# A change to a kernel

A Trainium2 kernel in raw Bass. Each change is traced through the code before it is run; then its result is given, and at the end why.

## The inputs

From the reference program:

~~~python
D_MODEL = 2048
BATCH = 1
SEQ = 256
DEPTH = 1
CHUNK = 64
HEAD_DIM = 128
N_HEADS_A = 8
N_HEADS_B = 8
WIDTH_A = N_HEADS_A * HEAD_DIM
WIDTH_B = N_HEADS_B * HEAD_DIM
MIX_WIDTH = WIDTH_A + WIDTH_B
LEFT_CHUNKS = 8
BAND = (LEFT_CHUNKS + 1) * CHUNK
MAX_REL = 128
IDX_HEADS = 16
IDX_DIM = 64
TOPK_MAX = 256
Q_BLOCK = 128
ROPE_THETA = 500000.0
ROPE_FRACTION = 4
PEER_HEADS = 8
PEER_KEYS = 128
PEER_EXPERTS = PEER_KEYS * PEER_KEYS
PEER_QDIM = 256
PEER_TOPK = 16
PEER_BLOCK = 128
PLE_DIM = 256
IN_PROJ_WIDTH = 3 * WIDTH_A + 3 * WIDTH_B + IDX_HEADS * IDX_DIM + IDX_DIM + IDX_HEADS
EPS = 1e-6
kernel_name = "hybrid_chunk_relpos_dsa_peer_block"
_drawn_inputs = setup_inputs
def setup_inputs(seed: int = 0) -> dict:
    key = jax.random.key(seed)
    ks = jax.random.split(key, 20)
    f32 = jnp.float32
    def nrm(k, shape, scale):
        return jax.random.normal(k, shape, f32) * scale
    def gain(k, shape):
        return 1.0 + 0.01 * jax.random.normal(k, shape, f32)
    x = jax.random.normal(ks[0], (BATCH, SEQ, D_MODEL), f32)
    p = jax.random.normal(ks[1], (DEPTH, BATCH, SEQ, PLE_DIM), f32)
    offset = jax.random.randint(ks[2], (BATCH, 1), 0, 1024, dtype=jnp.int32)
    positions = offset + jnp.arange(SEQ, dtype=jnp.int32)[None, :]
    return {
        "x": x,
        "p": p,
        "positions": positions,
        "norm_mix": gain(ks[3], (DEPTH, D_MODEL)),
        "w_in": nrm(ks[4], (DEPTH, D_MODEL, IN_PROJ_WIDTH), D_MODEL ** -0.5),
        "qk_norm_a": gain(ks[5], (DEPTH, 2, HEAD_DIM)),
        "qk_norm_b": gain(ks[6], (DEPTH, 2, HEAD_DIM)),
        "rel_bias": nrm(ks[7], (DEPTH, N_HEADS_A, 2 * MAX_REL + 1), 0.1),
        "w_out": nrm(ks[8], (DEPTH, MIX_WIDTH, D_MODEL), MIX_WIDTH ** -0.5),
        "norm_ffn": gain(ks[9], (DEPTH, D_MODEL)),
        "peer_query": nrm(ks[10], (DEPTH, D_MODEL, PEER_HEADS * PEER_QDIM), D_MODEL ** -0.5),
        "peer_sub_keys": nrm(ks[11], (DEPTH, 2, PEER_KEYS, PEER_QDIM // 2), (PEER_QDIM // 2) ** -0.5),
        "peer_u": nrm(ks[12], (DEPTH, PEER_EXPERTS, D_MODEL), D_MODEL ** -0.5),
        "peer_v": nrm(ks[13], (DEPTH, PEER_EXPERTS, D_MODEL), PEER_HEADS ** -0.5),
        "norm_ple": gain(ks[14], (DEPTH, D_MODEL)),
        "ple_gate": nrm(ks[15], (DEPTH, D_MODEL, D_MODEL), D_MODEL ** -0.5),
        "ple_proj": nrm(ks[16], (DEPTH, PLE_DIM, D_MODEL), PLE_DIM ** -0.5),
    }
def setup_inputs(seed=0):
    import zlib
    import numpy as np
    out = dict(_drawn_inputs(seed))
    spreads = {}
    factors = {'qk_norm_a': 8.0,
     'qk_norm_b': 7.147,
     'rel_bias': 3.004,
     'norm_ffn': 3.433,
     'norm_ple': 8.0}
    for name, (base, spread) in spreads.items():
        noise = np.random.default_rng([zlib.crc32(name.encode()), seed]).standard_normal(out[name].shape)
        drawn = base * np.exp(spread * noise) if base else spread * noise
        out[name] = __import__('jax').numpy.asarray(drawn.astype(out[name].dtype))
    for name, factor in factors.items():
        out[name] = (out[name] * factor).astype(out[name].dtype)
    return out
~~~

## The kernel

This version passes the check below. Parts that the changes do not touch are left out, as marked.

~~~python
from contextlib import ExitStack
import numpy as np
import concourse.bass as bass
from concourse import mybir
F32 = mybir.dt.float32
F32R = mybir.dt.float32r
U32 = mybir.dt.uint32
I32 = mybir.dt.int32
ALU = mybir.AluOpType
ACT = mybir.ActivationFunctionType
AX = mybir.AxisListType
P = 128
T = 256
TT = T // P
D = 2048
KC = D // P
HD = 128
HALF = 1024
ROUND = 8
RAW, HI, LO = 4, 4, 2
NH = 16
IH, IDIM = 16, 64
CH = 64
TOPK = 64
PH, PN, PK = 8, 128, 16
NE1 = 128
EPS = 1e-6
THETA = 500000.0
# ... lines 29 to 35 stand in the diff
B_PLAIN = B_SMALL + N_SMALL
B_QK = B_PLAIN + N_PLAIN
B_OUT = B_QK + N_QK
# ... lines 39 to 44 left out
AHEAD = HI - 1
# ... lines 46 to 49 left out
class Tally:
    def __init__(self, eng, sem):
        self.eng, self.sem = eng, sem
        self.total, self.i, self.per, self.k = 0, None, 0, 0
    def enter(self, i, per):
        self.i, self.per, self.k = i, per, 0
    def leave(self, n):
        assert self.k == self.per, (self.k, self.per)
        self.total += n * self.per
        self.i = None
    def mark(self, ins):
        ins.then_inc(self.sem, 1)
        if self.i is None:
            self.total += 1
            return self.total
        self.k += 1
        return self.i * self.per + (self.total + self.k)
    def now(self):
        return self.total if self.i is None else self.i * self.per + (self.total + self.k)
    def seq(self, ins):
        self.eng.wait_ge(self.sem, self.mark(ins))
def layer_kernel(nc, xT, pT, pos, norms, head_gains, bias_a, subkeys,
                 w_small, w_plain, w_qk, w_out, w_query, w_u, w_v, w_proj, w_gate, out):
    ctx = ExitStack()
    with ctx:
        def sb(name, shape, dt=F32):
            return ctx.enter_context(nc.sbuf_tensor(name, shape, dt))
        def sem(name):
            return ctx.enter_context(nc.semaphore(name))
        big = sb("big", [P, NE1 * T])
        X1 = sb("x_hi", [P, KC, T], F32R)
        X2 = sb("x_lo", [P, KC, T], F32R)
        WR = sb("w_raw", [P, RAW, HALF])
        WL = sb("w_lo", [P, LO, HALF], F32R)
        IOTA = sb("iota_row", [P, P])
        WH = sb("w_hi", [P, HI, HALF], F32R)
# ... lines 86 to 93 left out
        MISC = sb("misc", [P, 24])
        TOK2 = MISC[:, 22:24]
        RSTD1 = MISC[:, 0:2]
        SSC = MISC[:, 2:4]
# ... lines 98 to 100 left out
        def view(off, *shape, dt=None):
            n = int(np.prod(shape))
            v = big[:, off:off + n]
            if dt is not None:
                v = v.bitcast(dt)
            if len(shape) == 2:
                v = v.rearrange("p (a b) -> p a b", b=shape[1])
            elif len(shape) == 3:
                v = v.rearrange("p (a b c) -> p a b c", b=shape[1], c=shape[2])
            return v
        XT = view(24576, KC, T)
        SQ0 = view(28672, 4, HALF)
# ... lines 113 to 119 stand in the diff
        ANGK = view(14660, TT, 16)
        ANGA = view(14692, TT, 16)
        COS = view(14724, TT, 16)
        SIN = view(14756, TT, 16)
        COS8 = view(14788, TT, 8)
        SIN8 = view(14804, TT, 8)
# ... lines 126 to 140 left out
        T8 = ctx.enter_context(nc.sbuf_tensor("top8", [P, 8], F32))
        HT = view(0, KC, T)
# ... lines 143 to 147 left out
        SC = view(21760, 2, PN)
        SC2 = view(22016, 2, PN)
        V16 = view(22272, 2, PK)
        I16U = view(22304, 2, PK, dt=U32)
# ... lines 152 to 154 left out
        C16 = view(22432, PK)
        CIU = view(22448, PK, dt=U32)
        CAND = view(22528, PK, PK)
        CAND2 = view(22784, PK * PK)
        OH = view(23040, PK, PK)
# ... lines 160 to 166 stand in the diff
        h_scratch = nc.dram_tensor("h_scratch", (P, KC, T), F32, kind="Internal").ap()
        raw_ready = [sem(f"raw_ready{s}") for s in range(RAW)]
        hi_ready = sem("hi_ready")
        lo_ready = sem("lo_ready")
        pe_done = sem("pe_done")
# ... lines 172 to 178 left out
        x2_ready = sem("x2_ready")
        sq_ready = sem("sq_ready")
        sqsum_ready = sem("sqsum_ready")
        ss_mm = sem("ss_mm")
        ssc_ready = sem("ssc_ready")
        rstd_ready = sem("rstd_ready")
# ... lines 185 to 187 left out
        xblk_evac = sem("xblk_evac")
        angles_ready = sem("angles_ready")
        trig_ready = sem("trig_ready")
        qi_roped = sem("qi_roped")
        qk_normed = sem("qk_normed")
        it_mm, it_ready = sem("it_mm"), sem("it_ready")
        lg_mm, relu_ready, acc_done = sem("lg_mm"), sem("relu_ready"), sem("acc_done")
# ... lines 195 to 201 stand in the diff
        h_stored = sem("h_stored")
        subk_loaded = sem("subk_loaded")
        sk_mm, sall_ready = sem("sk_mm"), sem("sall_ready")
# ... lines 205 to 218 left out
        sq4_ready = sem("sq4_ready")
# ... lines 220 to 222 left out
        act_own, dve_own, pool_own = sem("act_own"), sem("dve_own"), sem("pool_own")
# ... lines 224 to 227 left out
        def _(sp):
            def load(slot, src, width):
                sp.dma_start(WR[:, slot % RAW, 0:width], src).then_inc(raw_ready[slot % RAW], 16)
            def stream(base, w, n, first=0):
                def tile(i, s):
                    sp.wait_ge(lo_ready, i * ROUND + (base + s + 1 - RAW))
                    load(s, w[bass.ds(i * ROUND + s, 1), :, :].rearrange("a p n -> p (a n)"), HALF)
                for s in range(first, ROUND if first else 0):
                    tile(0, s)
                with sp.Fori(1 if first else 0, n // ROUND) as i:
                    for s in range(ROUND):
                        tile(i, s)
            sp.dma_start(GAIN[:, :, :], norms).then_inc(norms_loaded, 16)
            for q in range(4):
                sp.dma_start(XT[:, 4 * q:4 * q + 4, :], xT[:, 4 * q:4 * q + 4, :]).then_inc(x_loaded[q], 16)
                for j in (2 * q, 2 * q + 1):
                    sp.dma_start(WR[:, q, (j % 2) * 2 * SMALL:(j % 2 + 1) * 2 * SMALL], w_small[j]).then_inc(raw_ready[q], 16)
            sp.dma_start(POSI, pos).then_inc(pos_loaded, 16)
            sp.dma_start(HG, head_gains).then_inc(hg_loaded, 16)
# ... lines 247 to 259 stand in the diff
            sp.wait_ge(h_ready, KC)
            sp.dma_start(h_scratch, HT).then_inc(h_stored, 16)
            stream(B_QUERY, w_query, N_QUERY, RAW)
            stream(B_U, w_u, N_U)
            def stream_v(first, end):
                with sp.Fori(first, end) as i:
                    for s in range(ROUND):
                        sp.wait_ge(lo_ready, i * ROUND + (B_V + s + 1 - RAW))
# ... lines 268 to 270 left out
            sp.wait_ge(c2_ready, 40)
            sp.wait_ge(h_stored, 16)
            sp.dma_start(HT, h_scratch).then_inc(ht_back, 16)
            sp.dma_start(PTIN, pT).then_inc(p_loaded, 16)
            stream_v(16, N_V // ROUND)
            for s in range(ROUND):
                sp.wait_ge(lo_ready, B_PROJ + s + 1 - RAW)
# ... lines 278 to 280 left out
            for k in (4, 8, 12, 14, 15, 16):
                sp.wait_ge(hout_ready, k)
                sp.dma_start(out[:, done:k, :], HT[:, done:k, :]).then_inc(out_stored, 16)
# ... lines 284 to 286 left out
        def _(pool):
# ... lines 288 to 323 left out
            for g in range(4):
# ... lines 325 to 330 left out
                ins = nc.gpsimd.tensor_tensor(q3, q3, HG[:, g, :].unsqueeze(1).broadcast_to([P, TT * 8, HD]), ALU.mult)
# ... lines 332 to 346 left out
            pool.nop().then_inc(sq_done, 1)
# ... lines 348 to 350 left out
            pool.wait_ge(x2_ready, 2 * KC)
            nc.gpsimd.tensor_tensor(HT, HT, RSTDB[:, :].unsqueeze(1).broadcast_to([P, KC, T]), ALU.mult).then_inc(hn_ready, 1)
            nc.gpsimd.memset(big[:, 24576:NE1 * T], 1.0).then_inc(ones_ready, 1)
            def onehots(pair):
                nc.gpsimd.tensor_copy(TOK2, TOKT[:, 1, bass.ds(pair * 2, 2)])
                pool.drain()
# ... lines 357 to 361 left out
            for pair in range(4):
# ... lines 363 to 366 left out
                nc.gpsimd.memset(big[:, o:o + part], 1.0).then_inc(ones_ready, 1)
            with pool.Fori(4, T // 2) as i:
                pool.wait_ge(g_mm, i)
                onehots(i)
# ... lines 371 to 377 stand in the diff
            own = Tally(act, act_own)
            def hi(s, n, width):
                act.wait_ge(raw_ready[s % RAW], wave(n, s % RAW))
                if not (isinstance(n, int) and n < HI):
                    act.wait_ge(pe_done, n + (1 - HI))
                nc.scalar.activation(WH[:, s % HI, 0:width], WR[:, s % RAW, 0:width], ACT.Copy).then_inc(hi_ready, 1)
            def wave(n, s):
                return 16 * (n // RAW + 1) if isinstance(n, int) else (n - s) * (16 // RAW) + 16
            def small(j):
                return WR[:, j // 2, (j % 2) * 2 * SMALL:(j % 2 + 1) * 2 * SMALL]
            act.wait_ge(norms_loaded, 16)
            for j in range(8):
                for k in (2 * j, 2 * j + 1):
                    if k % 4 == 0:
                        act.wait_ge(x_loaded[k // 4], 16)
                    nc.scalar.activation(X1[:, k, :], XT[:, k, :], ACT.Copy, scale=GAIN[:, 0, k:k + 1]).then_inc(x1_ready, 1)
                act.wait_ge(raw_ready[j // 2], 32)
                if j >= HI:
                    act.wait_ge(pe_done, j + 1 - HI)
                nc.scalar.activation(WH[:, j % HI, 0:2 * SMALL], small(j), ACT.Copy).then_inc(hi_ready, 1)
                if j % 2 == 1:
                    q = j // 2
                    nc.scalar.activation(SQ0[:, q, :], XT[:, 4 * q:4 * q + 4, :].rearrange("p a b -> p (a b)"),
                                         ACT.Square).then_inc(sq_ready, 1)
# ... lines 402 to 438 stand in the diff
                act.wait_ge(it_mm, pr + 2)
                if pr >= 2:
                    act.wait_ge(lg_mm, 2 * (pr - 1))
                nc.scalar.activation(QIT[:, pr % 2, :], ps[5 - pr % 2][:, 0:T], ACT.Copy).then_inc(it_ready, 1)
            def index_relu(h):
                act.wait_ge(lg_mm, h + 1)
                if h >= 2:
# ... lines 446 to 452 stand in the diff
                        h = u - AHEAD - 1
# ... lines 454 to 472 stand in the diff
                    s = j % 2
                    act.wait_ge(s_ready, j + 1)
# ... lines 475 to 480 left out
                if t < NH:
                    act.wait_ge(qk_tr, t + 1)
# ... lines 483 to 488 stand in the diff
                    if j >= 2:
                        act.wait_ge(o_mm, j - 1)
                    nc.scalar.activation(PT_[:, j % 2, :], ps[4 * (j % 2) + 2][:, 0:384], ACT.Copy).then_inc(pt_ready, 1)
                j = t - 4
# ... lines 493 to 499 stand in the diff
            for k in range(KC):
                act.wait_ge(h_ready, k + 1)
                nc.scalar.activation(X1[:, k, :], HT[:, k, :], ACT.Copy, scale=GAIN[:, 1, k:k + 1]).then_inc(x1_ready, 1)
            def s_evac(i, m):
                act.wait_ge(sk_mm, i * 4 + (m + 1))
                nc.scalar.activation(
                    SALL[:, :, bass.ds(i * 4 + m, 1), :].rearrange("p t a n -> p t (a n)"),
                    ps[4 + m][:, 0:T].rearrange("p (t n) -> p t n", t=TT), ACT.Copy).then_inc(sall_ready, 1)
            for u in range(AHEAD, ROUND + AHEAD):
                hi(u % ROUND, B_QUERY + u, HALF)
                if u == 6:
                    act.wait_ge(bc_mm, 1)
                    nc.scalar.activation(RSTDB[:, :], ps[7][:, 0:T], ACT.Copy).then_inc(rstdb_ready, 1)
# ... lines 513 to 520 left out
            act.wait_ge(pe_done, B_U)
            for k in range(KC):
                nc.scalar.activation(X1[:, k, :], HT[:, k, :], ACT.Copy, scale=GAIN[:, 1, k:k + 1]).then_inc(x1_ready, 1)
# ... lines 524 to 591 left out
        def _(dve):
            own = Tally(dve, dve_own)
            def lo(s, n, width):
                dve.wait_ge(hi_ready, n + 1)
                if not (isinstance(n, int) and n < LO):
                    dve.wait_ge(pe_done, n + (1 - LO))
                nc.vector.tensor_tensor(WL[:, s % LO, 0:width], WR[:, s % RAW, 0:width], WH[:, s % HI, 0:width].bitcast(F32),
                                        ALU.subtract).then_inc(lo_ready, 1)
            dve.wait_ge(norms_loaded, 16)
            for j in range(8):
                for k in (2 * j, 2 * j + 1):
                    dve.wait_ge(x1_ready, k + 1)
                    nc.vector.scalar_tensor_tensor(out=X2[:, k, :], in0=XT[:, k, :], scalar=GAIN[:, 0, k:k + 1],
                                                   in1=X1[:, k, :].bitcast(F32), op0=ALU.mult,
                                                   op1=ALU.subtract).then_inc(x2_ready, 1)
                dve.wait_ge(hi_ready, j + 1)
                if j >= LO:
                    dve.wait_ge(pe_done, j + 1 - LO)
                nc.vector.tensor_tensor(WL[:, j % LO, 0:2 * SMALL], WR[:, j // 2, (j % 2) * 2 * SMALL:(j % 2 + 1) * 2 * SMALL],
                                        WH[:, j % HI, 0:2 * SMALL].bitcast(F32), ALU.subtract).then_inc(lo_ready, 1)
            sq = SQ0.rearrange("p a b -> p (a b)")
            dve.wait_ge(sq_ready, 4)
            own.seq(nc.vector.tensor_tensor(sq[:, 0:2048], sq[:, 0:2048], sq[:, 2048:4096], ALU.add))
            lo(0, B_PLAIN, HALF)
            for w in (1024, 512):
                own.seq(nc.vector.tensor_tensor(sq[:, 0:w], sq[:, 0:w], sq[:, w:2 * w], ALU.add))
            nc.vector.tensor_tensor(sq[:, 0:256], sq[:, 0:256], sq[:, 256:512], ALU.add).then_inc(sqsum_ready, 1)
            dve.wait_ge(pos_loaded, 16)
            own.seq(nc.vector.tensor_copy(POSF, POSI))
            freq = np.float32(1.0) / np.power(np.float32(THETA), np.arange(16, dtype=np.float32) / np.float32(16))
# ... lines 622 to 624 left out
            dve.wait_ge(dve_own, own.total)
# ... lines 626 to 632 left out
            for c in (c1, c2, c3):
                own.seq(nc.vector.scalar_tensor_tensor(out=ANG, in0=ANGK, scalar=-c, in1=ANG, op0=ALU.mult, op1=ALU.add))
            lim = float(np.float32(3.1415925))
            own.seq(nc.vector.tensor_scalar(ANG, ANG, lim, -lim, ALU.min, ALU.max))
            own.seq(nc.vector.tensor_scalar(ANGK, ANG, -1.0, None, ALU.mult))
            own.seq(nc.vector.tensor_tensor(ANGA, ANG, ANGK, ALU.max))
            nc.vector.tensor_scalar(ANGA, ANGA, -1.0, float(np.pi / 2), ALU.mult, ALU.add).then_inc(angles_ready, 1)
            dve.wait_ge(ss_mm, 1)
            nc.vector.tensor_copy(SSC, ps[4][:, 0:2]).then_inc(ssc_ready, 1)
            with dve.Fori(0, N_PLAIN // ROUND) as i:
                for u in range(1, ROUND + 1):
                    lo(u % ROUND, i * ROUND + (B_PLAIN + u), HALF)
            dve.wait_ge(bias_loaded, 16)
            own.mark(nc.vector.memset(BIAS[0:CH, :, 64:128], NEG))
            own.mark(nc.vector.memset(BIAS[0:CH, :, 320:384], NEG))
            own.mark(nc.vector.memset(SCORE, 0.0))
            dve.wait_ge(dve_own, own.total)
            def index_add(h):
# ... lines 651 to 657 left out
                dve.nop().then_inc(acc_done, 1)
# ... lines 659 to 672 left out
                topk_round(r)
            own.seq(nc.vector.tensor_scalar(MASKB, SCORE, 0.5 * TAKEN, NEG, ALU.is_gt, ALU.mult))
# ... lines 675 to 680 stand in the diff
                    s = j % 2
                    dve.wait_ge(exp_ready, 2 * (j + 1))
                    own.seq(nc.vector.reciprocal(SMX[:, s, 2:4], SMX[:, s, 2:4]))
                    nc.vector.tensor_scalar(PR_[:, s, 0:128], PR_[:, s, 0:128], SMX[:, s, 2:3], None, ALU.mult)
                    nc.vector.tensor_scalar(PR_[:, s, 128:384], PR_[:, s, 128:384], SMX[:, s, 3:4], None,
                                            ALU.mult).then_inc(p_ready, 1)
                j = t - 1
                if 0 <= j < NH:
# ... lines 689 to 696 left out
                    nc.vector.tensor_reduce(SMX[:, s, 1:2], S_[:, s, 128:384], AX.X, ALU.max, negate=True).then_inc(s_ready, 1)
                j = t - 5
                if 0 <= j < NH:
# ... lines 700 to 719 stand in the diff
                dve.wait_ge(rstd_ready, which)
                for tt in range(TT):
                    ins = nc.vector.tensor_scalar(TMP[:, 0, tt * P:(tt + 1) * P], IDENT[:, :], RSC[:, tt:tt + 1], None, ALU.mult)
                ins.then_inc(diag_ready, 1)
            def q_evac(i, m):
                dve.wait_ge(pe_done, i * ROUND + (B_QUERY + 2 * m + 2))
                nc.vector.tensor_tensor(QT[:, m, :], ps[m][:, 0:T], RSTDB[:, :], ALU.mult).then_inc(q_ready, 1)
            for u in range(1, ROUND + 1):
                lo(u % ROUND, B_QUERY + u, HALF)
                if u == 2:
                    dve.wait_ge(ss_mm, 2)
                    nc.vector.tensor_copy(SSC, ps[6][:, 0:2]).then_inc(ssc_ready, 1)
# ... lines 732 to 739 left out
            with dve.Fori(1, N_QUERY // ROUND) as i:
                for u in range(1, ROUND + 1):
                    lo(u % ROUND, i * ROUND + (B_QUERY + u), HALF)
                    if u % 2 == 0:
                        m = u // 2 - 1
# ... lines 745 to 780 stand in the diff
                    own.seq(nc.vector.tensor_reduce(big[:, bass.ds(i * PK + (23552 + 256 * w), PK)], OH, AX.X, ALU.add))
            ROUTE_STEPS = 13
            for k in range(KC):
# ... lines 784 to 786 left out
            dve.wait_ge(dve_own, own.total)
            dve.wait_ge(sall_ready, 2 * PH)
            with dve.Fori(0, 16) as i:
# ... lines 790 to 797 stand in the diff
                    dve.wait_ge(g_mm, pair)
                for q in range(2):
                    ins = nc.vector.tensor_scalar(OHA[:, q, :], IOTA[:, :], TOKT[:, 0, bass.ds(pair * 2 + q, 1)],
                                                  TOKT[:, 2, bass.ds(pair * 2 + q, 1)], ALU.is_equal, ALU.mult)
                ins.then_inc(oha_ready, 1)
            dve.nop().then_inc(graw_ready, 1)
            for u in range(1, ROUND + 1):
                lo(u % ROUND, 16 * ROUND + B_U + u, HALF)
                if u == 1:
# ... lines 807 to 810 left out
                    nc.vector.tensor_tensor(g3, g3, GSUM.unsqueeze(2).broadcast_to([P, TT * PH, PK]), ALU.mult).then_inc(tok_ready, 1)
# ... lines 812 to 816 left out
            def apply_gates(group, bank):
                dve.wait_ge(g_mm, group * 2 + 2)
                c = big[:, :].rearrange("p (e t) -> p t e", t=T)[:, bass.ds(group * 4, 4), :]
                nc.vector.tensor_tensor(c, ps[bank][:, :].rearrange("p (q e) -> p q e", q=4), c, ALU.mult).then_inc(g_done, 1)
# ... lines 821 to 901 left out
        def _(pe):
            mm = nc.tensor.matmul
            def x_half(s, n, width, kk0, banks, cols, chunk_waits=False):
                pe.wait_ge(hi_ready, n + 1)
                for part in (1, 2):
                    w = WH[:, s % HI, :] if part == 1 else WL[:, s % LO, :]
                    if part == 2:
                        pe.wait_ge(lo_ready, n + 1)
                    for kk in range(2):
                        k = kk0 + kk
                        if chunk_waits and part == 1:
                            pe.wait_ge(x2_ready, k + 1)
                        for tt in range(TT):
                            for xpart in ((X1, X2) if part == 1 else (X1,)):
                                ins = mm(ps[banks + tt][:, 0:cols], xpart[:, k, tt * P:(tt + 1) * P],
                                         w[:, kk * cols:(kk + 1) * cols],
                                         start=(k == 0 and part == 1 and xpart is X1),
                                         stop=(k == KC - 1 and part == 2))
                ins.then_inc(pe_done, 1)
# ... lines 921 to 927 stand in the diff
                        ins = mm(ps[4][:, tt:tt + 1], SQ0[:, 0, tt * P:(tt + 1) * P], ONES[:, 0:1], start=True, stop=True)
                    ins.then_inc(ss_mm, 1)
            def block_pair(i, base, first_block, after=None):
                for b in range(2):
                    if isinstance(i, int):
                        need = first_block + b - 1
                        if need > 0:
                            pe.wait_ge(xblk_evac, need)
                    else:
                        pe.wait_ge(xblk_evac, i * 2 + (first_block + b - 1))
# ... lines 938 to 947 left out
            ins.then_inc(it_mm, 1)
            def qi_transpose(pr):
# ... lines 950 to 956 left out
                ins.then_inc(it_mm, 1)
            def index_head(h):
# ... lines 959 to 966 left out
                if h % 2 == 0 and pr + 1 < IH // 2:
                    qi_transpose(pr + 1)
            qi_transpose(0)
# ... lines 970 to 976 stand in the diff
                    if t % 8 == 0:
                        pe.wait_ge(qk_normed, 2 + t // 4)
                    if t >= 2:
                        pe.wait_ge(qkt_ready, t - 1)
                    g0, hh = (0, t) if t < 8 else (2, t - 8)
                    for g in range(2):
                        for tt in range(TT):
                            off = O_QK + 2048 * (g0 + g) + tt * 1024 + hh * HD
                            ins = nc.tensor.transpose(ps[4 * (t % 2)][:, (2 * g + tt) * P:(2 * g + tt + 1) * P],
# ... lines 986 to 991 stand in the diff
                    if j >= 2:
                        pe.wait_ge(pt_ready, j - 1)
# ... lines 994 to 997 left out
                if 0 <= j < NH:
                    s = j % 2
                    pe.wait_ge(qkt_ready, j + 1)
                    if j >= 2:
                        pe.wait_ge(s_ready, j - 1)
# ... lines 1003 to 1006 left out
                if 0 <= j < NH:
                    s = j % 2
                    v = V_[0] if j < 8 else V_[8]
                    hh = j % 8
                    pe.wait_ge(pt_ready, j + 1)
                    if j >= 2:
                        pe.wait_ge(o2_ready, j - 1)
# ... lines 1014 to 1044 stand in the diff
                ins.then_inc(ss_mm, 1)
            def spread(which):
                pe.wait_ge(diag_ready, which)
                mm(ps[7][:, 0:T], ONES[:, :], TMP[:, 0, :], start=True, stop=True).then_inc(bc_mm, 1)
# ... lines 1049 to 1054 left out
            for m in range(4):
                pe.wait_ge(h_ready, KC - 3 + m)
# ... lines 1057 to 1110 left out
            def v_units(i, peeled):
                for m in range(4):
                    pe.wait_ge(c2_ready, i * 4 + (m + 1))
                    for hf in range(2):
# ... lines 1115 to 1117 left out
                        for j in range(8):
                            k = 8 * hf + j
                            dst = ps[k // 2][:, (k % 2) * T:(k % 2 + 1) * T]
                            mm(dst, WH[:, s % HI, j * P:(j + 1) * P], X1[:, m, :],
                               start=(peeled and m == 0 and k % 2 == 0), stop=False, skip_group_check=True)
                            mm(dst, WH[:, s % HI, j * P:(j + 1) * P], X2[:, m, :], start=False, stop=False,
                               skip_group_check=True)
# ... lines 1125 to 1135 left out
            for u in range(ROUND):
# ... lines 1137 to 1141 left out
                pe.wait_ge(lo_ready, n + 1)
# ... lines 1143 to 1149 left out
                ins.then_inc(pe_done, 1)
            for m in range(16):
                if m < 4:
                    pe.wait_ge(proj_evac, 5 + m)
                else:
                    pe.wait_ge(gtmp_ready, m - 3)
# ... lines 1156 to 1166 stand in the diff
def kernel(x, p, positions, norm_mix, w_in, qk_norm_a, qk_norm_b, rel_bias, w_out, norm_ffn, peer_query,
           peer_sub_keys, peer_u, peer_v, norm_ple, ple_gate, ple_proj):
    import concourse.bacc as bacc
    from concourse.bass_utils import run_bass_kernel_spmd as run
    c = np.ascontiguousarray
    x, p, positions, w_in, w_out = (np.asarray(a) for a in (x, p, positions, w_in, w_out))
    w = w_in[0]
    A = 1024
    qa, ka, va, qb, kb, vb = (w[:, j * A:(j + 1) * A] for j in range(6))
    qi, ki, wi = w[:, 6 * A:7 * A], w[:, 7 * A:7 * A + IDIM], w[:, 7 * A + IDIM:]
    def chunks(a):
        return c(a.reshape(-1, P, a.shape[1]).transpose(1, 0, 2))
    def blocks(parts):
        a = np.concatenate(parts, axis=1).reshape(8, 2, P, -1, 512)
        return c(a.transpose(3, 0, 2, 1, 4).reshape(-1, P, HALF))
# ... lines 1182 to 1188 stand in the diff
    arrays = {
        "xT": chunks(x[0].T),
        "pT": chunks(p[0, 0].T),
# ... lines 1192 to 1194 left out
                                        (P, 4, HD))),
        "bias_a": c(np.asarray(rel_bias)[0][:, dist].transpose(1, 0, 2)),
        "subkeys": c(np.asarray(peer_sub_keys)[0].transpose(2, 0, 1)),
# ... lines 1198 to 1204 stand in the diff
        "w_proj": c(np.asarray(ple_proj)[0].reshape(2, P, 8, 2, P).transpose(2, 1, 3, 0, 4).reshape(8, P, 512)),
        "w_gate": units(ple_gate[0]),
    }
# ... lines 1208 to 1213 left out
~~~

## The check

Each version is built for the chip and then run in the instruction-level simulator with its race detector on. The run must end, and the outputs must be finite and agree with the reference within bounds. A version can fail by a data race, a semaphore race, a deadlock, NaN or inf, wrong values, a read of memory that it has not written, or a refusal by the build. The simulator fills memory that was never written with NaN and refuses most reads of bytes that still belong to an earlier tile.

## Change 1, to the kernel above

~~~diff
--- before.py
+++ after.py
@@ -29,7 +29,8 @@
 SCALE = float(HD) ** -0.5
 NEG = -1.0e30
 TAKEN = -3.0e38
-SMALL = 144
+SMALL = 256
+KIW = 2 * IDIM + IH
 N_SMALL, N_PLAIN, N_QK = 8, 48, 64
 N_OUT, N_QUERY, N_U, N_V, N_PROJ, N_GATE = 32, 32, 256, 256, 8, 32
 B_SMALL = 0
@@ -113,7 +114,7 @@
         O_QI, O_VB, O_VA, O_QK, O_KI = 0, 2048, 4096, 6144, 14336
         QI = view(O_QI, TT, IH, IDIM)
         V_ = {8: view(O_VB, TT, HALF), 0: view(O_VA, TT, HALF)}
-        KI = view(O_KI, TT, SMALL)
+        KI = view(O_KI, TT, KIW)
         POSI = view(14624, TT, dt=I32)
         POSF = view(14626, TT)
         ANG = view(14628, TT, 16)
@@ -160,7 +161,7 @@
         TOK = view(23552, 3, TT * PH * PK)
         IOTA16 = view(24320, PK)
         GSUM = view(24336, TT * PH)
-        SQ4 = view(10240, KC, T)
+        SQ4 = view(10240, 4, T)
         PROJ = view(4608, KC, T)
         PTIN = view(9728, 2, T)
         ps = [ctx.enter_context(nc.psum_tensor(f"bank{b}", [P, 512], F32)) for b in range(8)]
@@ -195,7 +196,7 @@
         qk_tr, qkt_ready = sem("qk_tr"), sem("qkt_ready")
         s_mm, s_ready, exp_ready, p_ready = sem("s_mm"), sem("s_ready"), sem("exp_ready"), sem("p_ready")
         pt_tr, pt_ready, o_mm, o1_ready, o2_ready = (sem(n) for n in ("pt_tr", "pt_ready", "o_mm", "o1_ready", "o2_ready"))
-        ht_loaded = sem("ht_loaded")
+        ht_loaded = [sem(f"ht_loaded{q}") for q in range(2)]
         h_ready = sem("h_ready")
         q_ready = sem("q_ready")
         sq_done = sem("sq_done")
@@ -247,13 +248,16 @@
             sp.dma_start(BIAS, bias_a).then_inc(bias_loaded, 16)
             stream(B_PLAIN, w_plain, N_PLAIN)
             stream(B_QK, w_qk, N_QK)
-            for s in range(RAW):
+            for s in range(6):
                 sp.wait_ge(lo_ready, B_OUT + s + 1 - RAW)
                 load(s, w_out[s], HALF)
+                if s == RAW - 1:
+                    sp.wait_ge(it_mm, 1 + IH // 2)
+                    sp.dma_start(HT[:, 0:8, :], xT[:, 0:8, :]).then_inc(ht_loaded[0], 16)
             sp.wait_ge(o_mm, NH)
-            sp.dma_start(HT, xT).then_inc(ht_loaded, 16)
+            sp.dma_start(HT[:, 8:16, :], xT[:, 8:16, :]).then_inc(ht_loaded[1], 16)
             sp.dma_start(SUBK, subkeys).then_inc(subk_loaded, 16)
-            stream(B_OUT, w_out, N_OUT, RAW)
+            stream(B_OUT, w_out, N_OUT, 6)
             for s in range(RAW):
                 sp.wait_ge(lo_ready, B_QUERY + s + 1 - RAW)
                 load(s, w_query[s], HALF)
@@ -371,7 +375,12 @@
             for b in range(KC // 2):
                 pool.wait_ge(h3_ready, b + 1)
                 h = HT[:, 2 * b:2 * b + 2, :]
-                nc.gpsimd.tensor_tensor(SQ4[:, 2 * b:2 * b + 2, :], h, h, ALU.mult).then_inc(sq4_ready, 1)
+                if b == 0:
+                    own.seq(nc.gpsimd.tensor_tensor(SQ4[:, 0:2, :], h, h, ALU.mult))
+                else:
+                    own.seq(nc.gpsimd.tensor_tensor(SQ4[:, 2:4, :], h, h, ALU.mult))
+                    own.seq(nc.gpsimd.tensor_tensor(SQ4[:, 0:2, :], SQ4[:, 0:2, :], SQ4[:, 2:4, :], ALU.add))
+            pool.nop().then_inc(sq4_ready, 1)
             inv_rms(3)
         @block.scalar
         def _(act):
@@ -402,37 +411,42 @@
             hi(0, B_PLAIN, HALF)
             hi(1, B_PLAIN + 1, HALF)
             hi(2, B_PLAIN + 2, HALF)
-            act.wait_ge(angles_ready, 1)
-            own.mark(nc.scalar.activation(SIN, ANG, ACT.Sin))
-            own.mark(nc.scalar.activation(COS, ANGA, ACT.Sin))
-            act.wait_ge(act_own, own.total)
-            nc.scalar.activation(COS8, COS[:, :, 0:16:2], ACT.Copy).then_inc(trig_ready, 1)
-            nc.scalar.activation(SIN8, SIN[:, :, 0:16:2], ACT.Copy).then_inc(trig_ready, 1)
-            act.nop().then_inc(trig_ready, 1)
-            act.wait_ge(rstd_ready, 1)
-            act.wait_ge(pe_done, B_PLAIN)
-            for tt in range(TT):
-                ins = nc.scalar.activation(KI[:, tt, :], ps[2 + tt][:, 0:SMALL], ACT.Copy, scale=RSTD1[:, tt:tt + 1])
-            ins.then_inc(xblk_evac, 1)
-            def evac_block(n_end, bank, dst, squares=None):
+            def evac_block(n_end, bank, dst, squares=None, tiles=(0, 1)):
                 act.wait_ge(pe_done, n_end)
                 if squares is not None:
                     act.wait_ge(act_own, own.now())
-                for tt in range(TT):
+                for tt in tiles:
                     if squares is not None:
                         for hh in range(4):
                             own.mark(nc.scalar.activation(SQJ[:, 4 * tt + hh, :], ps[bank + tt][:, hh * HD:(hh + 1) * HD], ACT.Square,
                                                  scale=RSTD1[:, tt:tt + 1], accum_out=squares(tt, hh)))
                     ins = nc.scalar.activation(dst(tt), ps[bank + tt][:, :], ACT.Copy, scale=RSTD1[:, tt:tt + 1])
-                ins.then_inc(xblk_evac, 1)
+                if tiles[-1] == TT - 1:
+                    ins.then_inc(xblk_evac, 1)
             SQJ = view(28672, 8, HD)
-            with act.Fori(0, 3) as i:
+            def plain_blocks(i, first=False):
                 for u in range(AHEAD, 16 + AHEAD):
                     hi(u % ROUND, i * 16 + (B_PLAIN + u), HALF)
+                    if first and u == 5:
+                        act.wait_ge(rstd_ready, 1)
+                        for tt in range(TT):
+                            ins = nc.scalar.activation(KI[:, tt, :], ps[2 + tt][:, 0:KIW], ACT.Copy, scale=RSTD1[:, tt:tt + 1])
+                        ins.then_inc(xblk_evac, 1)
+                    if first and u == 7:
+                        act.wait_ge(angles_ready, 1)
+                        own.mark(nc.scalar.activation(SIN, ANG, ACT.Sin))
+                        own.mark(nc.scalar.activation(COS, ANGA, ACT.Sin))
+                        act.wait_ge(act_own, own.total)
+                        nc.scalar.activation(COS8, COS[:, :, 0:16:2], ACT.Copy).then_inc(trig_ready, 1)
+                        nc.scalar.activation(SIN8, SIN[:, :, 0:16:2], ACT.Copy).then_inc(trig_ready, 1)
+                        act.nop().then_inc(trig_ready, 1)
                     if u % 8 == AHEAD - 1:
                         b = u // 8 - 1
                         evac_block(i * 16 + (B_PLAIN + 8 * (b + 1)), 2 * b,
                                    lambda tt: big[:, bass.ds(i * 2048 + (tt * 1024 + b * 512), 512)])
+            plain_blocks(0, first=True)
+            with act.Fori(1, 3) as i:
+                plain_blocks(i)
             act.wait_ge(it_mm, 1)
             nc.scalar.activation(KIT, ps[4][:, 0:T], ACT.Copy).then_inc(it_ready, 1)
             def qi_evac(pr):
@@ -446,7 +460,11 @@
                     act.wait_ge(acc_done, h - 1)
                 nc.scalar.activation(RELU[:, h % 2, :], ps[6 + h % 2][:, 0:384], ACT.Relu,
                                      scale=float(IDIM) ** -0.5 * float(IH) ** -0.5).then_inc(relu_ready, 1)
-            def qk_blocks(i, index=False):
+            def qk_evac(i, b, tiles=(0, 1)):
+                evac_block(i * 16 + (B_QK + 8 * (b + 1)), 2 * b,
+                           lambda tt: big[:, bass.ds(i * 2048 + (O_QK + tt * 1024 + b * 512), 512)],
+                           lambda tt, hh: big[:, bass.ds(i * 16 + (15616 + tt * 8 + b * 4 + hh), 1)], tiles)
+            def qk_blocks(i, index=False, last=False):
                 for u in range(AHEAD, 16 + AHEAD):
                     hi(u % ROUND, i * 16 + (B_QK + u), HALF)
                     if index and u > AHEAD:
@@ -454,19 +472,18 @@
                         index_relu(h)
                         if h % 2 == 0 and h + 2 < IH:
                             qi_evac(h // 2 + 1)
-                    if u % 8 == AHEAD - 1:
-                        b = u // 8 - 1
-                        evac_block(i * 16 + (B_QK + 8 * (b + 1)), 2 * b,
-                                   lambda tt: big[:, bass.ds(i * 2048 + (O_QK + tt * 1024 + b * 512), 512)],
-                                   lambda tt, hh: big[:, bass.ds(i * 16 + (15616 + tt * 8 + b * 4 + hh), 1)])
+                    if u % 8 == AHEAD - 1 and not (last and u > ROUND + AHEAD):
+                        qk_evac(i, u // 8 - 1)
                 if index:
                     index_relu(IH - 1)
             qi_evac(0)
             qk_blocks(0, index=True)
-            with act.Fori(1, 4) as i:
+            with act.Fori(1, 3) as i:
                 own.enter(i - 1, 16)
                 qk_blocks(i)
-                own.leave(3)
+                own.leave(2)
+            qk_blocks(3, last=True)
+            hi(3, B_OUT + 3, HALF)
             for t in range(NH + 4):
                 j = t - 2
                 if 0 <= j < NH:
@@ -483,6 +500,8 @@
                     if t >= 2:
                         act.wait_ge(s_mm, t - 1)
                     nc.scalar.activation(QKT[:, t % 2, :], ps[4 * (t % 2)][:, :], ACT.Copy).then_inc(qkt_ready, 1)
+                if t in (1, 2):
+                    qk_evac(3, 1, (t - 1,))
                 j = t - 3
                 if 0 <= j < NH:
                     act.wait_ge(pt_tr, j + 1)
@@ -493,7 +512,11 @@
                 if 0 <= j < NH:
                     act.wait_ge(o_mm, j + 1)
                     nc.scalar.activation(X1[:, j, :], ps[4 * (j % 2) + 3][:, 0:T], ACT.Copy).then_inc(o1_ready, 1)
-            with act.Fori(0, N_OUT // ROUND) as i:
+                if t >= NH + 2:
+                    hi(t - NH + 2, B_OUT + t - NH + 2, HALF)
+            for u in range(6, ROUND + AHEAD):
+                hi(u % ROUND, B_OUT + u, HALF)
+            with act.Fori(1, N_OUT // ROUND) as i:
                 for u in range(AHEAD, ROUND + AHEAD):
                     hi(u % ROUND, i * ROUND + (B_OUT + u), HALF)
             act.wait_ge(pe_done, B_QUERY)
@@ -675,6 +698,7 @@
             with dve.Fori(4, N_QK // ROUND) as i:
                 for u in range(1, ROUND + 1):
                     lo(u % ROUND, i * ROUND + (B_QK + u), HALF)
+            lo(1, B_OUT + 1, HALF)
             for t in range(NH + 5):
                 j = t - 2
                 if 0 <= j < NH:
@@ -700,20 +724,26 @@
                     dve.wait_ge(o1_ready, j + 1)
                     nc.vector.tensor_tensor(X2[:, j, :], ps[4 * (j % 2) + 3][:, 0:T], X1[:, j, :].bitcast(F32),
                                             ALU.subtract).then_inc(o2_ready, 1)
+                if t in (NH + 1, NH + 2):
+                    lo(t - NH + 1, B_OUT + t - NH + 1, HALF)
             def x2_part(k, gain, ready):
                 dve.wait_ge(x1_ready, ready)
                 nc.vector.scalar_tensor_tensor(out=X2[:, k, :], in0=HT[:, k, :], scalar=GAIN[:, gain, k:k + 1],
                                                in1=X1[:, k, :].bitcast(F32), op0=ALU.mult,
                                                op1=ALU.subtract).then_inc(x2_ready, 1)
-            dve.wait_ge(ht_loaded, 16)
-            with dve.Fori(0, N_OUT // ROUND) as i:
-                for u in range(1, ROUND + 1):
+            def out_round(i, first):
+                for u in range(first, ROUND + 1):
                     lo(u % ROUND, i * ROUND + (B_OUT + u), HALF)
-                    if u % 2 == 0:
-                        m = u // 2 - 1
+                    if u >= 5:
+                        m = u - 5
                         dve.wait_ge(pe_done, i * ROUND + (B_OUT + u))
                         h = at(i * 4 + m)
                         nc.vector.tensor_tensor(h, ps[m][:, 0:T], h, ALU.add).then_inc(h_ready, 1)
+            dve.wait_ge(ht_loaded[0], 16)
+            out_round(0, 4)
+            dve.wait_ge(ht_loaded[1], 16)
+            with dve.Fori(1, N_OUT // ROUND) as i:
+                out_round(i, 1)
             for k in range(KC):
                 x2_part(k, 1, KC + k + 1)
             def diagonals(which):
@@ -745,36 +775,39 @@
                         if m == 0:
                             dve.wait_ge(sk_mm, i * 4)
                         q_evac(i, m)
-            def top16(values, indices, src, spare):
+            def top8(values, indices, src, spare):
                 dve.drain()
-                nc.vector.max(values[:, 0:8], src)
+                nc.vector.max(values, src)
                 dve.drain()
-                nc.vector.max_index(indices[:, 0:8], values[:, 0:8], src)
-                nc.vector.match_replace(spare, values[:, 0:8], src, TAKEN)
-                dve.drain()
-                nc.vector.max(values[:, 8:16], spare)
-                dve.drain()
-                nc.vector.max_index(indices[:, 8:16], values[:, 8:16], spare)
+                nc.vector.max_index(indices, values, src)
+                if spare is not None:
+                    nc.vector.match_replace(spare, values, src, TAKEN)
                 dve.drain()
             def route(i, step):
-                if step == 0:
-                    own.mark(nc.vector.tensor_copy(SC.rearrange("p a b -> p (a b)"), big[:, bass.ds(i * 256 + 17408, 256)]))
-                    top16(V16[:, 0, :], I16U[:, 0, :], SC[:, 0, :], SC2[:, 0, :])
-                if step == 1:
-                    top16(V16[:, 1, :], I16U[:, 1, :], SC[:, 1, :], SC2[:, 1, :])
+                if step in (0, 2):
+                    w = step // 2
+                    if w == 0:
+                        own.mark(nc.vector.tensor_copy(SC.rearrange("p a b -> p (a b)"), big[:, bass.ds(i * 256 + 17408, 256)]))
+                    top8(V16[:, w, 0:8], I16U[:, w, 0:8], SC[:, w, :], SC2[:, w, :])
+                if step in (1, 3):
+                    w = step // 2
+                    top8(V16[:, w, 8:16], I16U[:, w, 8:16], SC2[:, w, :], None)
+                if step == 3:
                     own.seq(nc.vector.tensor_copy(I16F, I16U))
-                if step == 2:
+                if step == 4:
                     own.mark(nc.vector.tensor_tensor(CAND, V16[:, 0, :].unsqueeze(2).broadcast_to([P, PK, PK]),
                                                     V16[:, 1, :].unsqueeze(1).broadcast_to([P, PK, PK]), ALU.add))
-                    top16(C16, CIU, CAND.rearrange("p a b -> p (a b)"), CAND2)
-                if step == 3:
+                    top8(C16[:, 0:8], CIU[:, 0:8], CAND.rearrange("p a b -> p (a b)"), CAND2)
+                if step == 5:
+                    top8(C16[:, 8:16], CIU[:, 8:16], CAND2, None)
+                if step == 6:
                     own.seq(nc.vector.tensor_scalar(IJU[:, 0, :], CIU, 4, None, ALU.logical_shift_right))
                     own.seq(nc.vector.tensor_scalar(IJU[:, 1, :], CIU, 15, None, ALU.bitwise_and))
                     own.seq(nc.vector.tensor_copy(IJF, IJU))
                     own.seq(nc.vector.tensor_scalar(big[:, bass.ds(i * PK + (23552 + 512), PK)], C16, C16[:, 0:1], None,
                                                     ALU.subtract))
-                if step in (3, 4):
-                    w = step - 3
+                if step in (6, 7):
+                    w = step - 6
                     own.seq(nc.vector.tensor_tensor(OH, IJF[:, w, :].unsqueeze(2).broadcast_to([P, PK, PK]),
                                                     IOTA16.unsqueeze(1).broadcast_to([P, PK, PK]), ALU.is_equal))
                     own.seq(nc.vector.tensor_tensor(OH, OH, I16F[:, w, :].unsqueeze(1).broadcast_to([P, PK, PK]), ALU.mult))
@@ -790,8 +823,7 @@
                 own.enter(i, ROUTE_STEPS)
                 for u in range(1, ROUND + 1):
                     lo(u % ROUND, i * ROUND + (B_U + u), HALF)
-                    if u in (1, 3, 5, 7, 8):
-                        route(i, (1, 3, 5, 7, 8).index(u))
+                    route(i, u - 1)
                 own.leave(16)
             def onehots(pair):
                 if not (isinstance(pair, int) and pair == 0):
@@ -921,7 +953,7 @@
             for j in range(8):
                 x_half(j, j, 2 * SMALL, 2 * j, 2, SMALL, chunk_waits=True)
             def input_squares(e):
-                if e == 0:
+                if e == 2:
                     pe.wait_ge(consts, 2)
                     pe.wait_ge(sqsum_ready, 1)
                     for tt in range(TT):
@@ -970,7 +1002,26 @@
             block_pair(0, B_QK, 7, after=index_head)
             with pe.Fori(1, 4) as i:
                 block_pair(i, B_QK, 7)
-            pe.wait_ge(xblk_evac, 15)
+            def half(n, s, bank, hf, xa, xb, chunks=None):
+                pe.wait_ge(hi_ready, n + 1)
+                for kk in range(8):
+                    if chunks is not None:
+                        pe.wait_ge(x2_ready, chunks + 8 * hf + kk + 1)
+                    for xpart in (xa, xb):
+                        mm(ps[bank][:, 0:T], WH[:, s % HI, kk * P:(kk + 1) * P], xpart[:, 8 * hf + kk, :],
+                           start=(hf == 0 and kk == 0 and xpart is xa), stop=False)
+                pe.wait_ge(lo_ready, n + 1)
+                for kk in range(8):
+                    ins = mm(ps[bank][:, 0:T], WL[:, s % LO, kk * P:(kk + 1) * P], xa[:, 8 * hf + kk, :],
+                             start=False, stop=(hf == 1 and kk == 7))
+                ins.then_inc(pe_done, 1)
+            def unit(i, base, m, bank, xa, xb, chunks=None, after=None):
+                for hf in range(2):
+                    s = 2 * m + hf
+                    half(i * ROUND + (base + s), s, bank, hf, xa, xb, chunks)
+                    if after is not None:
+                        after(hf)
+            pe.wait_ge(xblk_evac, 14)
             pe.wait_ge(relu_ready, IH)
             for t in range(NH + 4):
                 if t < NH:
@@ -986,6 +1037,8 @@
                                                       big[:, off:off + HD], IDENT[:, :])
                     ins.then_inc(qk_tr, 1)
                 j = t - 3
+                if j == 0:
+                    pe.wait_ge(xblk_evac, 15)
                 if 0 <= j < NH:
                     s = j % 2
                     pe.wait_ge(p_ready, j + 1)
@@ -1014,31 +1067,20 @@
                     mm(ps[4 * s + 3][:, 0:256], v[:, 0, hh * HD:(hh + 1) * HD], PT_[:, s, 0:256], start=True, stop=False)
                     mm(ps[4 * s + 3][:, 128:256], v[:, 1, hh * HD:(hh + 1) * HD], PT_[:, s, 256:384], start=False,
                        stop=True).then_inc(o_mm, 1)
-            def unit(i, base, m, bank, xa, xb, chunks=None, after=None):
-                for hf in range(2):
-                    s = 2 * m + hf
-                    n = i * ROUND + (base + s)
-                    pe.wait_ge(hi_ready, n + 1)
-                    for kk in range(8):
-                        if chunks is not None:
-                            pe.wait_ge(x2_ready, chunks + 8 * hf + kk + 1)
-                        for xpart in (xa, xb):
-                            mm(ps[bank][:, 0:T], WH[:, s % HI, kk * P:(kk + 1) * P], xpart[:, 8 * hf + kk, :],
-                               start=(hf == 0 and kk == 0 and xpart is xa), stop=False)
-                    pe.wait_ge(lo_ready, n + 1)
-                    for kk in range(8):
-                        ins = mm(ps[bank][:, 0:T], WL[:, s % LO, kk * P:(kk + 1) * P], xa[:, 8 * hf + kk, :],
-                                 start=False, stop=(hf == 1 and kk == 7))
-                    ins.then_inc(pe_done, 1)
-                    if after is not None:
-                        after(hf)
+                if t >= NH:
+                    m = t - NH
+                    pe.wait_ge((qkt_ready, s_ready, pt_ready, o2_ready)[m], NH - 1)
+                    pe.wait_ge(o2_ready, 8)
+                    half(B_OUT + m, m, m, 0, X1, X2)
             pe.wait_ge(o2_ready, NH)
             for m in range(4):
-                unit(0, B_OUT, m, m, X1, X2)
+                half(B_OUT + 4 + m, 4 + m, m, 1, X1, X2)
             with pe.Fori(1, N_OUT // ROUND) as i:
                 for m in range(4):
                     pe.wait_ge(h_ready, i * 4 + (m - 3))
-                    unit(i, B_OUT, m, m, X1, X2)
+                    half(i * ROUND + (B_OUT + m), m, m, 0, X1, X2)
+                for m in range(4):
+                    half(i * ROUND + (B_OUT + 4 + m), 4 + m, m, 1, X1, X2)
             def sum_squares(bank, src):
                 for tt in range(TT):
                     ins = mm(ps[bank][:, tt:tt + 1], src[:, tt * P:(tt + 1) * P], ONES[:, 0:1], start=True, stop=True)
@@ -1156,11 +1198,11 @@
                 unit(m // 4, B_GATE, m % 4, m % 4, X1, X2, chunks=3 * KC if m == 0 else None)
                 if m == 0:
                     pe.wait_ge(h3_ready, KC // 2)
-                    pe.wait_ge(sq4_ready, KC // 2)
-                    for k in range(KC):
-                        for tt in range(TT):
+                    pe.wait_ge(sq4_ready, 1)
+                    for tt in range(TT):
+                        for k in range(2):
                             ins = mm(ps[6][:, tt:tt + 1], SQ4[:, k, tt * P:(tt + 1) * P], ONES[:, 0:1],
-                                     start=(k == 0 and tt == 0), stop=(k == KC - 1), skip_group_check=True)
+                                     start=(k == 0), stop=(k == 1))
                     ins.then_inc(ss_mm, 1)
                 if m == 1:
                     spread(2)
@@ -1182,7 +1224,7 @@
     def units(a):
         a = np.asarray(a).reshape(2, 8, P, -1, P)
         return c(a.transpose(3, 0, 2, 1, 4).reshape(-1, P, HALF))
-    small = np.concatenate([ki, ki, wi], axis=1).reshape(8, 2, P, SMALL).transpose(0, 2, 1, 3).reshape(8, P, 2 * SMALL)
+    small = np.concatenate([ki, ki, wi, ki, wi, wi, wi], axis=1).reshape(8, 2, P, SMALL).transpose(0, 2, 1, 3).reshape(8, P, 2 * SMALL)
     q = np.arange(P)[:, None]
     k0, k1 = np.arange(P)[None, :], np.arange(T)[None, :]
     dist = np.concatenate([np.clip(q - k0, -128, 128), np.clip(q + P - k1, -128, 128)], axis=1) + 128
@@ -1198,7 +1240,7 @@
         "w_small": c(small),
         "w_plain": blocks([qi, vb, va]),
         "w_qk": blocks([qa, ka, qb, kb]),
-        "w_out": units(w_out[0]),
+        "w_out": c(units(w_out[0]).reshape(4, 4, 2, P, HALF).transpose(0, 2, 1, 3, 4).reshape(N_OUT, P, HALF)),
         "w_query": units(peer_query[0]),
         "w_u": c(np.asarray(peer_u)[0].reshape(NE1, P, 2, 8, P).transpose(0, 2, 4, 3, 1).reshape(2 * NE1, P, HALF)),
         "w_v": c(np.asarray(peer_v)[0].reshape(NE1, P, D)),
~~~

### Trace

**Step 1. The hunks in order.**
- Constants: `SMALL` 144→256; new `KIW`=144.
- `KI` viewed with `KIW`; `SQ4` shrinks to 4 chunks at 10240.
- `ht_loaded` becomes two semaphores.
- SP: six `w_out` tiles preloaded; `HT[:, 0:8]` loaded after `it_mm` 9, `HT[:, 8:16]` after `o_mm` 16; stream from 6.
- Pool: squares folded into `SQ4[0:2]`; one `sq4_ready`.
- ACT: `KI` evacuation and trigonometry moved into `plain_blocks(0, first=True)` at u=5 and u=7; the last QK evacuation (banks 2, 3) moved into attention steps 1 and 2; `hi` for `B_OUT+3..5` moved.
- DVE: `lo(1..3, B_OUT+..)` moved early; `out_round`; `top8`; eight route steps.
- PE: `input_squares` fires at `e == 2` instead of `e == 0`; `half`; first halves of the output projection at t=16..19 in banks 0..3; new half order; `SQ4` matmuls.
- Host: `small` padded to 256 columns; `w_out` reordered.

**Step 2. Small tiles.** The concatenation gives 64+64+16+64+16+16+16 = 256 columns. A pair takes 512 columns of WR and two pairs fill 1024 = HALF. `x_half` writes 256 columns of banks 2 and 3, and `KI` copies only 144. The view ends at 14336+288 = 14624, where `POSI` begins. Shapes agree.

**Step 3. KI evacuation at u=5.** Could PE overwrite banks 2 and 3 first? In the first pair, b=0 has `need` = 0 and no wait, and b=1 has `pe.wait_ge(xblk_evac, 1)`. With the second block in banks 2 and 3, that wait protects KI's data. `rstd_ready` ≥ 1 is now waited for after `hi` of `B_PLAIN+5`, which itself needs `pe_done` ≥ 13+1-4 = 10, so two plain halves must be complete. The old position of the `rstd_ready` wait put no such demand ahead of it. The chain that feeds `rstd_ready` therefore has to be followed.

**Step 4. The chain to `rstd_ready`.** PE's input sum of squares waits on `sqsum_ready`, runs into `ps[4]` and increments `ss_mm`. DVE copies it: `dve.wait_ge(ss_mm, 1)`, then `SSC`, then `ssc_ready`. The question is what each engine must have done before its part.

DVE in program order: eight small `lo` (`lo_ready` = 8), `lo(0, B_PLAIN, HALF)` (`lo_ready` = 9), the folds, the angles, then `dve.wait_ge(ss_mm, 1)`. Only after it comes `with dve.Fori(0, N_PLAIN // ROUND)`, whose first call is `lo(1, B_PLAIN + 1)`. Lines 622-624 and 626-632 are left out. A plain `lo` hidden there would be repeated by this loop, which starts exactly at tile 1, so the printed count leaves `lo_ready` = 9 at the wait.

PE: `input_squares(e)` now acts when `e == 2`. The call site in `block_pair` is left out. The same hook takes `index_head`, which needs h = 0..15 in one pair of 16 halves, and ACT calls `index_relu(u - AHEAD - 1)` once per half. So the hook runs once per `x_half`, numbered 0..15.
- Hook after the half: call 2 follows halves 0, 1 and 2, n = 8, 9 and 10.
- Hook before the half: call 2 still follows halves 0 and 1, n = 8 and 9.

In both readings half n=9 must finish first, and `x_half` holds `pe.wait_ge(lo_ready, n + 1)` = 10 ahead of its part-2 matmuls.

Numbers: `lo_ready` is 9. PE passes n=8, stops in n=9 waiting for 10. The tenth increment belongs to `lo(1, B_PLAIN+1)`, behind `dve.wait_ge(ss_mm, 1)`. The first `ss_mm` increment lies behind PE's n=9. Later `ss_mm` increments come from `sum_squares` and the `SQ4` matmuls, further down PE's stream. This is a closed cycle between DVE and PE. With the old `e == 0`, at most half n=8 preceded the squares, and `lo_ready` = 9 allowed it.

**Step 5. Does another engine open the cycle?** ACT converts `B_PLAIN` to `B_PLAIN+2` without `ss_mm`; `hi(3, B_PLAIN+3)` needs `pe_done` 8, and `hi` of `B_PLAIN+4` needs `pe_done` 9, which n=8 supplies. `hi` of `B_PLAIN+5` needs 10 and stalls. SP needs `lo_ready` ≥ 10 for `B_PLAIN+5` and stalls too. Neither increments `lo_ready` or `ss_mm`. The cycle stands.

**Step 6. Early HT load.** `HT[:, 0:8]` is columns 0..2047, the `QI` region. `it_mm` ≥ 9 counts one KI and eight QI transposes, so those reads are over. Whether attention buffers share these columns is in left-out lines. `HT[:, 8:16]` covers `V_[8]` and waits for all `o_mm`.

**Step 7. Late QK evacuation.** Banks 2 and 3 are read at ACT steps 1 and 2. PE first writes bank 2 at t=3, after `pe.wait_ge(xblk_evac, 15)`. Banks 0 and 1 are covered by 14. The place of `SQJ` against the attention buffers is not printed.

**Step 8. Early output halves.** At t=16, bank 0 was last used by transpose 14, and `qkt_ready` 15 covers it. Bank 1: `s_ready` 15. Bank 2: `pt_ready` 15. Bank 3 at t=19: `o2_ready` 15 covers head 14. `X1`, `X2` chunks 0..7 are covered by `o2_ready` 8. DVE's `lo(2)` at t=17 needs `pe_done` `B_OUT+1`, given at PE t=16; `lo(3)` at t=18 needs `B_OUT+2`, given at t=17. ACT's `hi(4)` at t=18 needs `B_OUT+1`. These waits all point backwards.

**Step 9. Output rounds.** Tiles are ordered round, half, m on the host, matching s = m and 4+m. DVE at u=5 waits for `pe_done` `B_OUT+5`, the second half of m=0. In round 1 PE waits for `h_ready` 1..4 before reusing banks 0..3. The numbers agree.

**Step 10. Routing and SQ4.** Steps 0..7 fit u=1..8. Marks: 1 at step 0, 1 at step 3, 1 at step 4, 4 at step 6, then 3 each for w=0 and w=1, total 13 = `ROUTE_STEPS`. In `SQ4`, each `own.seq` waits before the next fold, and tt=0's group is complete before tt=1's start clears bits in bank 6.

**Step 11. Weighing.** The cycle of step 4 needs no particular timing and occurs in the first plain block, before the changed phases of steps 6 to 10. The unseen overlaps of steps 6 and 7 would come later. The forecast is that PE waits for `lo_ready` 10 while DVE waits for `ss_mm` 1, and the run never ends.

Verdict before the run: it deadlocks (chance of passing: 4 in 100).

### Result

The version deadlocked.

~~~text
DeadlockException: Deadlock detected!
simulate(): machine quiescent with 40 timeline(s) still parked — deadlock:
  core 0 I-10060: parked on SemWait { wait: SyncWait { sync_type: semaphore, id: 105, ant_name: Some("lo_ready"), wait_mode: sem_ge_reg, wait_value: None, wait_reg: Some("SP_tmp_123") }, receive_overhead_ns: 0 }
  core 0 I-1097: parked on SemWait { wait: SyncWait { sync_type: semaphore, id: 101, ant_name: Some("raw_ready1"), wait_mode: sem_ge_imm, wait_value: Some(64), wait_reg: None }, receive_overhead_ns: 4 }
  core 0 I-2907: parked on SemWait { wait: SyncWait { sync_type: semaphore, id: 120, ant_name: Some("ss_mm"), wait_mode: sem_ge_imm, wait_value: Some(1), wait_reg: None }, receive_overhead_ns: 7 }
  core 0 I-4983: parked on SemWait { wait: SyncWait { sync_type: semaphore, id: 105, ant_name: Some("lo_ready"), wait_mode: sem_ge_imm, wait_value: Some(10), wait_reg: None }, receive_overhead_ns: 29 }
[cut]
~~~

## Trying a fix

Step 4 found this fault: "lo_ready" wait_value 10 is PE's part-2 wait in half n=9, and "ss_mm" wait_value 1 is DVE's wait ahead of its plain loop. `e == 2` set it off. Producing `lo(1)` and `lo(2)` before DVE's wait preserves the deferred squares.

~~~diff
--- before.py
+++ after.py
@@ -661,7 +661,11 @@
             own.seq(nc.vector.tensor_tensor(ANGA, ANG, ANGK, ALU.max))
             nc.vector.tensor_scalar(ANGA, ANGA, -1.0, float(np.pi / 2), ALU.mult, ALU.add).then_inc(angles_ready, 1)
+            lo(1, B_PLAIN + 1, HALF)
+            lo(2, B_PLAIN + 2, HALF)
             dve.wait_ge(ss_mm, 1)
             nc.vector.tensor_copy(SSC, ps[4][:, 0:2]).then_inc(ssc_ready, 1)
-            with dve.Fori(0, N_PLAIN // ROUND) as i:
+            for u in range(3, ROUND + 1):
+                lo(u % ROUND, B_PLAIN + u, HALF)
+            with dve.Fori(1, N_PLAIN // ROUND) as i:
                 for u in range(1, ROUND + 1):
                     lo(u % ROUND, i * ROUND + (B_PLAIN + u), HALF)
~~~

The early tiles need `hi_ready` 10 and 11 and `pe_done` 8 and 9, all available without `ss_mm`. They raise `lo_ready` to 11, enough for halves n=8 to 10 in either reading of the hook. The peeled round still emits u=1 to 8 once, so later counts are unchanged. ACT's `rstd_ready` wait follows `hi` of `B_PLAIN+5`, so PE keeps its inputs. The main risk is the unprinted overlaps of steps 6 and 7, now reached for the first time. Chance of passing: 72 in 100.

The patched version passed the check.

The run confirms that two tiles ahead of `dve.wait_ge(ss_mm, 1)` open the cycle, and nothing behind it fails this check; the patched version was not run on a chip. It cures the fault and keeps `e == 2`. DVE's `SSC` copy now stands behind tiles 9 and 10, whose `pe_done` waits of 8 and 9 PE meets before its squares. The peeled loop was not tested apart from the two early calls. The hook call in `block_pair` is left out, so whether the second early tile is needed is not shown: with the hook before the half, `lo_ready` 10 would be enough.

## Why change 1 failed

The rule comes from the code's own waits: a tile increment that PE needs before it can signal must not be queued behind the DVE wait for that signal. Before the change, `if e == 0:` put at most half n=8 ahead of the squares, and the nine tiles that DVE had issued by then covered it. The same semaphores and queues would hang a chip; that is not run.

The trace in hindsight. The forecast was right, and step 4 decided it. One detail of step 4 is inexact: in DVE's order the first fold stands before `lo(0, B_PLAIN, HALF)`, which changes no count. Step 5 says of `hi` of `B_PLAIN+5` that it "needs 10 and stalls". The `pe_done` value is right, but ACT waits on `raw_ready` first, and I-1097 fits that wait: n=13 gives 16 * (13 // 4 + 1) = 64. Step 4 rested on the left-out hook call and tried both placements; it also inferred that the left-out DVE lines hold no plain `lo`, which PE's parked wait bears out. Step 3 assumed the left-out plain `block_pair` call with `first_block` 1. The doubts in steps 6 and 7 lie behind the hang; the failing run does not reach them, and those lines pass the check in the patched version.

To carry over. When a signal is moved later in one engine's stream past other waits, count the increments for those waits that the engine awaiting the signal issues before its own wait; if the signal now needs more than that and no other engine supplies them, the two engines stop each other.
